# A change to a kernel

A Trainium2 kernel in raw Bass. Each change is traced through the code before it is run; then its result is given, and at the end why.

## The inputs

From the reference program:

~~~python
D_MODEL = 1024
BATCH = 1
SEQ = 256
DEPTH = 2
D_MIX = D_MODEL
HEAD_DIM = 64
RET_HEADS = 4
RET_WIDTH = RET_HEADS * HEAD_DIM
RET_CHUNK = 128
ROPE_BASE = 10000.0
NSA_HEADS = 8
NSA_KV_HEADS = 2
NSA_GROUP = NSA_HEADS // NSA_KV_HEADS
NSA_WIDTH = NSA_HEADS * HEAD_DIM
NSA_KV_WIDTH = NSA_KV_HEADS * HEAD_DIM
CMP_LEN = 32
CMP_STRIDE = 16
SEL_LEN = 64
N_SELECT = 16
WINDOW = 512
NSA_QBLOCK = 64
N_BRANCH = 3
FORCE_SCORE = 1.0e4
LRU_WIDTH = D_MIX - RET_WIDTH - NSA_WIDTH
LRU_BLOCKS = 4
LRU_BLOCK_DIM = LRU_WIDTH // LRU_BLOCKS
CONV_WIDTH = 4
LRU_C = 8.0
DEEPNORM_ALPHA = (2.0 * DEPTH) ** 0.25
DEEPNORM_BETA = (8.0 * DEPTH) ** -0.25
LN_EPS = 1e-5
IN_SIZES = (RET_WIDTH,) * 4 + (NSA_WIDTH,) + (NSA_KV_WIDTH,) * 6 + (NSA_WIDTH, NSA_HEADS * N_BRANCH, LRU_WIDTH, LRU_WIDTH)
D_IN = sum(IN_SIZES)
IN_SPLIT_POINTS = tuple(int(v) for v in np.cumsum(IN_SIZES)[:-1])
DEPTH_2 = 1
GRID_W = 64
CTX_LEN = 256
EPS = 1e-6
MLSTM_HEADS = 4
MLSTM_DH = 128
MLSTM_CHUNK = 128
def setup_inputs(seed=0):
    out = dict(first_inputs(seed))
    for name, value in second_inputs(seed + 1).items():
        if name != "x":
            out[name + "_2"] = value
    return out
def setup_inputs(seed=0):
    import zlib
    import numpy as np
    out = dict(_drawn_inputs(seed))
    spreads = {}
    factors = {'lru_b_a': 8.0,
     'lru_b_x': 8.0,
     'norm_mix_g_2': 3.138,
     'mlstm_norm_g_2': 16.994,
     'attn_q_norm_g_2': 8.0,
     'attn_k_norm_g_2': 8.0,
     'attn_sink_2': 8.0,
     'norm_ffn_g_2': 4.5}
    for name, (base, spread) in spreads.items():
        noise = np.random.default_rng([zlib.crc32(name.encode()), seed]).standard_normal(out[name].shape)
        drawn = base * np.exp(spread * noise) if base else spread * noise
        out[name] = __import__('jax').numpy.asarray(drawn.astype(out[name].dtype))
    for name, factor in factors.items():
        out[name] = (out[name] * factor).astype(out[name].dtype)
    return out
~~~

## The kernel

This version passes the check below. Parts that the changes do not touch are left out, as marked.

~~~python
import concourse.bass as bass
from concourse import mybir
from contextlib import ExitStack
import numpy as np
F32 = mybir.dt.float32
I32 = mybir.dt.int32
U32 = mybir.dt.uint32
ALU = mybir.AluOpType
ACT = mybir.ActivationFunctionType
AX = mybir.AxisListType
P = 128
D = 1024
KC = D // P
S = 256
TT = S // P
# ... lines 16 to 25 left out
MH = 4
# ... lines 27 to 44 left out
C_ID = 0
# ... lines 46 to 97 left out
    full = np.full((P, P), NEG)
# ... lines 99 to 102 left out
        at = C_MM + (d * TT + t) * 512
# ... lines 104 to 120 left out
def program(nc, a, out):
    ctx = ExitStack()
    sems = {}
    def sem(name):
        if name not in sems:
            sems[name] = ctx.enter_context(nc.semaphore(name))
        return sems[name]
    def sb(name, width, dt=F32):
        return ctx.enter_context(nc.sbuf_tensor(name, [P, width], dt))
    with ctx:
# ... lines 131 to 143 left out
        def take(n, at=None):
# ... lines 145 to 156 left out
        chunks += [("w2c", 0, 0), ("w2c", 0, 1), ("wo", 1, 0), ("ada", 0, 5), ("wo", 1, 1), ("w2", 0, 4)]
        chunks += [("w2", 0, 5), ("ada", 0, 6), ("w2", 0, 0), ("w2", 0, 2), ("ada", 0, 7), ("w2", 0, 1), ("w2", 0, 3)]
        for c in range(4):
            chunks += [("ada", 0, 8 + c), ("w2", 0, 6 + c)]
# ... lines 161 to 170 left out
        ident = const[:, C_ID:C_ID + P]
# ... lines 172 to 214 left out
        akv = take(4 * 256).rearrange("p (t c) -> p t c", t=4)
# ... lines 216 to 218 left out
        gate_rows = (gate_mix, gate_ffn)
# ... lines 220 to 226 left out
        mqT = take(MH * S).rearrange("p (h s) -> p h s", h=MH)
        mo_t = take(TT * 512).rearrange("p (t c) -> p t c", t=TT)
        aqT = take(4 * S).rearrange("p (r s) -> p r s", r=4)
        akT = take(512)
# ... lines 231 to 238 left out
        rows = [arena[0:8, rows_at + j * 512:rows_at + (j + 1) * 512] for j in range(8)]
        m_lat = aqT.rearrange("p r s -> p (r s)").rearrange("p (t c) -> p t c", t=TT)
# ... lines 241 to 355 left out
        fcol = take_small(2 * TT * 8).rearrange("p (d t c) -> p d t c", d=2, t=TT)
# ... lines 357 to 379 left out
        def full(eng, name):
            j = jobs[name]
            eng.wait_ge(bank_full[j.bank], j.nth + 1)
            return psum[j.bank]
        def free(ins, name):
            ins.then_inc(bank_free[jobs[name].bank], 1)
        def taken(eng, name):
            j = jobs[name]
            eng.wait_ge(bank_free[j.bank], j.nth + 1)
        w_full = [sem(f"w_full{s}") for s in range(NW + 2)]
        def width(chunk):
            if chunk[0] == "w1" and chunk[2] == 4:
                return KC * 280
            if chunk[0] == "w2" and chunk[2] == 2:
# ... lines 394 to 410 left out
        def _(pe):
            def job(name, kind="rot"):
                n = count[kind]
                count[kind] += 1
                bank, nth = (n % NBANK, n // NBANK) if kind == "rot" else (NBANK + n % NACC, n // NACC)
                jobs[name] = Done(bank, nth)
                if nth:
                    pe.wait_ge(bank_free[bank], nth)
                return psum[bank]
            def finish(ins, name):
                ins.then_inc(bank_full[jobs[name].bank], 1)
# ... lines 422 to 425 left out
            def w_used(chunk, name):
                chunk_last[chunk] = name
            def project(name, lhs, w, cols):
                bank = job(name)
# ... lines 430 to 432 left out
                finish(ins, name)
# ... lines 434 to 438 left out
            def context(n):
                if n < 4:
                    w = weights(("w2c", 0, 0)).rearrange("p (k c) -> p k c", k=KC)
                    bank = job(("mkc", n))
                    finish(project_t(bank, 0, w, n * P, hT[:, :, 0:S], S), ("mkc", n))
                    if n == 3:
                        w_used(("w2c", 0, 0), ("mkc", n))
                elif n < 8:
                    tt, half = divmod(n - 4, 2)
                    w = weights(("w2c", 0, 1)).rearrange("p (k c) -> p k c", k=KC)
                    project(("mvc", n), [hT[:, k, tt * P:(tt + 1) * P] for k in range(KC)], w[:, :, half * S:(half + 1) * S], S)
                    if n == 7:
                        w_used(("w2c", 0, 1), ("mvc", n))
                elif n < 10:
                    if n == 8:
                        pe.wait_ge(sem("in_small"), 64)
                    project(("wg", n - 8), [hT[:, k, (n - 8) * P:(n - 7) * P] for k in range(KC)], wg2, 16)
                else:
                    m, half = divmod(n - 10, 2)
                    pe.wait_ge(sem("g_diag"), m + 1)
                    bank = job(("gb", m, half))
                    finish(pe.matmul(bank[:, :], const[:, C_ONE:C_ONE + 1].to_broadcast([P, P]), g_diag[:, half * 512:(half + 1) * 512],
                                     start=True, stop=True), ("gb", m, half))
            def transposes(name, blocks):
                bank = job(name)
                for j, blk in enumerate(blocks):
                    rows_in = blk.ap[0][1]
                    cols = blk.ap[-1][1]
                    ins = pe.transpose(bank[0:cols, j * P:j * P + rows_in], blk, ident[0:rows_in, 0:rows_in])
                finish(ins, name)
# ... lines 469 to 472 left out
            for layer in range(DEPTH):
# ... lines 474 to 484 left out
                def query_rows(t):
                    if L == 0 and t == 0:
                        w = slot(("w1", 0, 1)).rearrange("p (k c) -> p k c", k=KC)
                        bank = job(("rqk", 0, 0))
# ... lines 489 to 494 left out
                        finish(ins, ("rqk", 0, 0))
# ... lines 496 to 498 left out
                def lru_columns(t):
                    w = weights(("w1", L, 0)).rearrange("p (k c) -> p k c", k=KC)
                    bank = job(("lxg", L, t))
                    for b in range(4):
                        ins = project_t(bank, b * P, w, b * P, xT[:, :, t * P:(t + 1) * P], P)
                    finish(ins, ("lxg", L, t))
# ... lines 505 to 513 left out
                w_used(("w1", L, 1), ("rqk", L, 1))
                w_used(("w1", L, 0), ("lxg", L, 1))
                w = weights(("w1", L, 2)).rearrange("p (k c) -> p k c", k=KC)
                for j in range(2):
                    bank = job(("q", L, j))
                    for b in range(2):
                        ins = project_t(bank, b * S, w, (2 * j + b) * P, xT, S)
                    finish(ins, ("q", L, j))
                w_used(("w1", L, 2), ("q", L, 1))
                w = weights(("w1", L, 3)).rearrange("p (k c) -> p k c", k=KC)
                for j, name in enumerate(("kcvc", "kskw")):
                    bank = job((name, L))
                    for b in range(2):
                        ins = project_t(bank, b * S, w, (2 * j + b) * P, xT, S)
                    finish(ins, (name, L))
                w_used(("w1", L, 3), ("kskw", L))
# ... lines 530 to 532 left out
                for n, name in enumerate(("lr", "li")):
                    bank = job((name, L))
# ... lines 535 to 540 left out
                    finish(ins, (name, L))
# ... lines 542 to 544 left out
                w_used(("w1", L, 4), ("vg", L, 1))
                w = weights(("cmp", L, 0)).rearrange("p (b l e) -> p b l e", b=2, l=CMP_L)
                taken(pe, ("kcvc", L))
                bank = job(("kc", L))
# ... lines 549 to 553 left out
                finish(ins, ("kc", L))
                vc_bank = [job(("vc", L, g)) for g in range(2)]
                for l in range(CMP_L):
                    for g in range(2):
# ... lines 558 to 560 left out
                        if l == CMP_L - 1:
                            finish(ins, ("vc", L, g))
                w_used(("cmp", L, 0), ("vc", L, 1))
# ... lines 564 to 570 left out
                for j, (s, t) in enumerate(((0, 0), (0, 1), (1, 1))):
                    two = [job(("rs", L, j, odd)) for odd in range(2)]
                    for n in range(2):
                        for odd in range(2):
# ... lines 575 to 577 left out
                            if n == 1:
                                finish(ins, ("rs", L, j, odd))
# ... lines 580 to 582 left out
                for t in range(TT):
                    two = [job(("nc", L, t, g)) for g in range(2)]
                    for h in range(4):
                        for g in range(2):
# ... lines 587 to 589 left out
                            if h == 3:
                                finish(ins, ("nc", L, t, g))
                project(("rvg", L, 1), [xT[:, k, P:2 * P] for k in range(KC)], w, 512)
                w_used(("w1", L, 5), ("rvg", L, 1))
# ... lines 594 to 596 left out
                for t in range(TT):
                    taken(pe, ("rvg", L, t))
                    bank = job(("ro", L, t))
# ... lines 600 to 605 left out
                    finish(ins, ("ro", L, t))
                taken(pe, ("kskw", L))
                def nsa_scores(p):
                    t, r = rounds[p]
                    nk = (t + 1) * P
                    for g in range(2):
                        half = slice(g * HD, (g + 1) * HD)
                        bank = job(("ns", L, 2 * p + g))
                        finish(pe.matmul(bank[:, 0:2 * nk].rearrange("p (b k) -> p b k", b=2),
# ... lines 615 to 622 left out
                def nsa_values(p):
                    t, r = rounds[p]
                    if r == 0:
                        job(("no", L, t), "acc")
                    bank = psum[jobs[("no", L, t)].bank]
                    for g in range(2):
                        taken(pe, ("nT", L, 2 * p + g))
                    last = 2 * (t + 1)
                    for n in range(last + 1):
                        for g in range(2):
                            half = slice(g * HD, (g + 1) * HD)
                            if n == 0:
                                v, weight = vc[0:CMP_N, half], cmpT[0:CMP_N, t, 4 * g + r, :]
                            else:
                                b, s = divmod(n - 1, t + 1)
                                v = nsa_v[:, s, b * P + g * HD:b * P + (g + 1) * HD]
                                weight = of_pair(probsT, p, g)[:, (n - 1) * P:n * P]
                            ins = pe.matmul(bank[half, r * P:(r + 1) * P], v, weight, start=(n == 0), stop=(n == last))
                    if r == 3:
                        finish(ins, ("no", L, t))
                def gate_columns_t(piece):
                    w = weights(("w1", L, 6)).rearrange("p (k c) -> p k c", k=KC)
                    bank = job(("ng", L, piece))
                    finish(project_t(bank, 0, w, piece * P, xT, S), ("ng", L, piece))
                    if piece == 3:
                        w_used(("w1", L, 6), ("ng", L, 3))
                def mixed_transposes(t):
                    pe.wait_ge(sem("y_ret"), TT * L + t + 1)
                    transposes(("yT", L, t), [y[:, t, j * P:(j + 1) * P] for j in range(2)])
                def first_rows(q):
                    if q == 0:
                        pe.wait_ge(sem("y_lru"), L + 1)
                        taken(pe, ("yT", L, 0))
                        taken(pe, ("no", L, 0))
                    w = weights(("wo", L, q // 2)).rearrange("p (k c) -> p k c", k=KC)
                    project(("wq", L, q), [yT[:, k, 0:P] for k in range(KC)], w[:, :, (q % 2) * S:(q % 2 + 1) * S], S)
                nsa_scores(0)
                nsa_scores(1)
                if L == DEPTH - 1:
                    pe.wait_ge(sem("ctx_rows"), 2)
                    for t in range(TT):
                        row_blocks("hc", hc_x, t)
                for t in range(TT):
                    pe.wait_ge(sem("cmp_scaled"), TT * L + t + 1)
                    for half in range(2):
                        bank = job(("cT", L, t, half))
                        for j in range(4):
                            ins = pe.transpose(bank[0:CMP_N, j * P:(j + 1) * P], cmp_s[:, t, 4 * half + j, :], ident)
                        finish(ins, ("cT", L, t, half))
                gate_columns_t(0)
                gate_columns_t(1)
                for g in range(2):
                    taken(pe, ("vc", L, g))
                for t in range(TT):
                    taken(pe, ("vg", L, t))
                    for half in range(2):
                        taken(pe, ("cT", L, t, half))
                for p in range(len(rounds)):
                    nsa_transposes(p)
                    if p + 2 < len(rounds):
                        nsa_scores(p + 2)
                    if p:
                        nsa_values(p - 1)
                    if p in (0, 1):
                        gate_columns_t(p + 2)
                    if L == DEPTH - 1 and p >= 2:
                        if p == 2:
                            for t in range(TT):
# ... lines 691 to 697 stand in the diff
                    if p == 7:
                        mixed_transposes(1)
                    if p >= 5:
                        first_rows(p - 5)
                nsa_values(len(rounds) - 1)
                first_rows(3)
                taken(pe, ("yT", L, 1))
                taken(pe, ("no", L, 1))
                for half in range(2):
                    w = weights(("wo", L, half)).rearrange("p (k c) -> p k c", k=KC)
                    project(("wo", L, half), [yT[:, k, P:2 * P] for k in range(KC)], w, 512)
                    w_used(("wo", L, half), ("wo", L, half))
            hlT = hT[:, :, S:2 * S]
# ... lines 711 to 716 stand in the diff
                    w = weights(("w2", 0, c)).rearrange("p (k c) -> p k c", k=KC)
                    project((name, t), [hlT[:, k, t * P:(t + 1) * P] for k in range(KC)], w, 512)
            for c, name in ((4, "aq"), (5, "mog")):
                w_used(("w2", 0, c), (name, 1))
            for tt in range(2, 4):
                project(("wg", tt), [hT[:, k, tt * P:(tt + 1) * P] for k in range(KC)], wg2, 16)
            w = weights(("w2", 0, 0)).rearrange("p (k c) -> p k c", k=KC)
            for j in range(2):
                bank = job(("mkl", j))
                for b in range(2):
                    ins = project_t(bank, b * S, w, (2 * j + b) * P, hlT, S)
                finish(ins, ("mkl", j))
            w_used(("w2", 0, 0), ("mkl", 1))
            for tt in range(4):
                taken(pe, ("wg", tt))
            for n, name in enumerate(("gi", "gf")):
                bank = job((name,))
                for tt in range(4):
                    ins = pe.transpose(bank[0:8, tt * P:(tt + 1) * P], gate_tok[:, tt, n * 8:(n + 1) * 8], ident)
                finish(ins, (name,))
            w = weights(("w2", 0, 2)).rearrange("p (k c) -> p k c", k=KC)
            for tt in range(4):
                project(("akv", tt), [hT[:, k, tt * P:(tt + 1) * P] for k in range(KC)], w, 256)
            w_used(("w2", 0, 2), ("akv", 3))
            w = weights(("w2", 0, 1)).rearrange("p (k c) -> p k c", k=KC)
            for tt in range(2, 4):
                project(("mv", tt), [hT[:, k, tt * P:(tt + 1) * P] for k in range(KC)], w, 512)
            w_used(("w2", 0, 1), ("mv", 3))
# ... lines 745 to 773 stand in the diff
                    half = slice(g * HD, (g + 1) * HD)
# ... lines 775 to 780 stand in the diff
                    transposes(("aT_", 2 * p + g), [soft[:, p % 2, g * 512 + j * P:g * 512 + (j + 1) * P] for j in range(4)])
            def attn_values(p):
                t, r = rounds[p]
                if r == 0:
                    job(("ao", t), "acc")
                bank = psum[jobs[("ao", t)].bank]
                for g in range(2):
                    taken(pe, ("aT_", 2 * p + g))
                for s in range(4):
                    for g in range(2):
                        half = slice(g * HD, (g + 1) * HD)
                        ins = pe.matmul(bank[half, r * P:(r + 1) * P], akv[:, s, P + g * HD:P + (g + 1) * HD],
                                        softT[:, p % 2, g * 512 + s * P:g * 512 + (s + 1) * P], start=(s == 0), stop=(s == 3))
                if r == 3:
                    finish(ins, ("ao", t))
            def branch_gate(n):
                c, t, q = n // 4, (n // 2) % 2, n % 2
                w = weights(("w2", 0, 6 + c)).rearrange("p (k c) -> p k c", k=KC)
                project(("gate", n), [hlT[:, k, t * P:(t + 1) * P] for k in range(KC)], w[:, :, q * S:(q + 1) * S], S)
                if n % 4 == 3:
                    w_used(("w2", 0, 6 + c), ("gate", n))
            def branch(name, src, half, t):
                wb = weights(("br", 0, half)).rearrange("p (k c) -> p k c", k=KC)
                k0 = 0 if name == "bm" else 4
                project((name, half, t), [src[:, k, t * P:(t + 1) * P] for k in range(4)], wb[:, k0:k0 + 4, :], 512)
            def key_rows(h):
                for d in range(2):
                    c = d * 4 + h
                    bank = job(("G", d, h))
                    finish(pe.matmul(bank[:, :], ident[0:8, c:c + 1].to_broadcast([8, P]), rows[5 + d],
                                     start=True, stop=True), ("G", d, h))
            def mlstm_scores(h):
                for t in range(TT):
# ... lines 814 to 821 stand in the diff
                    attn_scores(p + 2)
                if p:
                    attn_values(p - 1)
                if 1 <= p < 7:
                    branch_gate(2 * p - 2)
                    branch_gate(2 * p - 1)
                if p == 6:
                    for n in range(4):
                        taken(pe, ("mkc", n))
                        taken(pe, ("mvc", 4 + n))
                    for j in range(2):
                        taken(pe, ("mkl", j))
                        taken(pe, ("mv", 2 + j))
                        taken(pe, ("mq", j))
                    key_rows(0)
                if p == 7:
                    mlstm_scores(0)
                    key_rows(1)
            branch_gate(12)
            attn_values(len(rounds) - 1)
            def between(n):
                if n < 4:
                    branch_gate(12 + n)
                elif n < 8:
                    if n == 4:
                        for t in range(TT):
                            taken(pe, ("ao", t))
                    branch("ba", aT, (n - 4) // 2, n % 2)
            def mlstm_transposes(i):
                pe.wait_ge(sem("mlstm_s"), i + 1)
                transposes(("mT_", i), [probs2[:, i % 2, j * P:(j + 1) * P] for j in range(4)])
            def mlstm_values(i):
                h, t = mitems[i]
                if h == 0:
                    job(("mo", t), "acc")
                bank = psum[jobs[("mo", t)].bank]
                taken(pe, ("mT_", i))
                for s in range(4):
                    ins = pe.matmul(bank[:, h * P:(h + 1) * P], probs2T[:, i % 2, s * P:(s + 1) * P],
                                    mv[:, s, h * P:(h + 1) * P], start=(s == 0), stop=(s == 3))
                if h == MH - 1:
                    finish(ins, ("mo", t))
            for h in range(MH):
                for t in range(TT):
                    i = TT * h + t
                    mlstm_transposes(i)
                    if t == 0 and h + 2 < MH:
                        key_rows(h + 2)
                    between(i + 1)
                    mlstm_values(i)
                    if t == 0 and h + 1 < MH:
                        mlstm_scores(h + 1)
            def latent_transposes(t):
                pe.wait_ge(sem("m_lat"), t + 1)
                transposes(("mT", t), [m_lat[:, t, j * P:(j + 1) * P] for j in range(4)])
            def merged_transposes(t, half):
                pe.wait_ge(sem("mrg"), 2 * t + half + 1)
                transposes(("gT", t, half), [mrg[:, t, (4 * half + j) * P:(4 * half + j + 1) * P] for j in range(4)])
            def out_rows(half, t):
                w = weights(("wo2", 0, half)).rearrange("p (k c) -> p k c", k=KC)
                project(("wo2", half, t), [mrgT[:, k, t * P:(t + 1) * P] for k in range(KC)], w, 512)
                if t:
                    w_used(("wo2", 0, half), ("wo2", half, t))
            def key_scores(t, j):
                bank = job(("ps", t, j))
                for b in range(4):
                    l = 4 * j + b
                    ins = pe.matmul(bank[:, b * P:(b + 1) * P], pqT[:, l, t * P:(t + 1) * P], sub[:, l // 2, l % 2, :],
                                    start=True, stop=True)
                finish(ins, ("ps", t, j))
            def head_scores(h):
                taken(pe, ("pq0", h))
                bank = job(("ps0", h))
                for b in range(2):
                    ins = pe.matmul(bank[:, b * P:(b + 1) * P], pqT[:, 2 * h + b, 0:P], sub[:, h, b, :], start=True, stop=True)
                finish(ins, ("ps0", h))
# ... lines 898 to 900 left out
            def head_queries(h):
# ... lines 902 to 905 left out
                bank = job(("pq0", h))
                for b in range(2):
                    ins = project_t(bank, b * P, w, (2 * h + b) * P, xT[:, :, 0:P], P)
                finish(ins, ("pq0", h))
# ... lines 910 to 912 left out
            def queries(c, b, t):
# ... lines 914 to 917 left out
                finish(project_t(job(("pq", c, b, t)), 0, w, b * P, xT[:, :, t * P:(t + 1) * P], P), ("pq", c, b, t))
                if t and b == 3:
                    w_used(("pq", 0, c), ("pq", c, b, t))
# ... lines 921 to 938 left out
            for half in range(2):
                w_used(("br", 0, half), ("bm", half, 1))
# ... lines 941 to 955 left out
            for t in range(TT):
                sums_of = [job(("pv", t, half), "rot" if t else "acc") for half in range(2)]
                for n in range(EH * TOPK):
                    at = t * EH * TOPK + n
                    pe.wait_ge(sem("diag_ready"), at + 1)
                    for half in range(2):
                        ins = pe.matmul(sums_of[half][:, :], diag[:, at % NDIAG, :], v_row[slot_of[at]][:, half * 512:(half + 1) * 512],
                                        start=(n == 0), stop=(n == EH * TOPK - 1), skip_group_check=True)
                        if n == EH * TOPK - 1 and half == 0:
                            finish(ins, ("pv", t, 0))
# ... lines 966 to 977 left out
        def _(sp):
            sp.dma_start(x3[:, 0, :], a["x"][0:P, :]).then_inc(sem("in_x0"), 16)
            sp.dma_start(ident, a["const"][:, C_ID:C_ID + P]).then_inc(sem("in_ident"), 16)
            sp.dma_start(slot(("w1", 0, 1))[:, 0:SLOT // 2], a["w1"][0, 1][:, 0:SLOT // 2]).then_inc(sem("w_first"), 16)
            for chunk in loads:
# ... lines 983 to 1001 left out
                src = {"cmp": lambda: a["cmp"][L], "w1": lambda: a["w1b"][L] if c == 4 else a["w1"][L, c if c < 4 else c - 1],
                       "wo": lambda: a["wo"][L, c], "ada": lambda: a["ada"][ADA_ORDER[c]],
                       "w2": lambda: a["w2b"] if c == 2 else a["w2"][c if c < 2 else c - 1],
                       "w2c": lambda: a["w2"][c],
# ... lines 1006 to 1027 left out
                if chunk == ("w2", 0, 3):
# ... lines 1029 to 1037 left out
        def _(act):
# ... lines 1039 to 1042 left out
            def copy(dst, src, scale=1.0):
                return act.activation(dst, src, ACT.Copy, scale=scale)
            def gate_columns(tt):
                bank = full(act, ("wg", tt))
                free(copy(gate_tok[:, tt, :], bank[:, 0:16]), ("wg", tt))
# ... lines 1048 to 1054 left out
            def gate_diagonal(m):
                act.wait_ge(sem("ada_bias"), 2 + m)
                for k in range(KC):
                    ins = copy(g_diag[:, k * P:(k + 1) * P], ident, modT[:, 3 * m + 2, k, 0:1])
                ins.then_inc(sem("g_diag"), 1)
            def context(n):
                if n < 4:
                    bank = full(act, ("mkc", n))
                    free(copy(mkT[:, n, 0:S], bank[:, 0:S], K_SCALE), ("mkc", n))
                elif n < 8:
                    tt, half = divmod(n - 4, 2)
                    bank = full(act, ("mvc", n))
                    free(copy(mv[:, tt, half * S:(half + 1) * S], bank[:, 0:S]), ("mvc", n))
                elif n < 10:
                    gate_columns(n - 8)
                else:
                    m, half = divmod(n - 10, 2)
                    bank = full(act, ("gb", m, half))
                    free(copy(gate_rows[m][:, half * 512:(half + 1) * 512], bank[:, :]), ("gb", m, half))
                    if n == 11:
                        gate_diagonal(1)
# ... lines 1076 to 1080 left out
            for L in range(DEPTH):
                for t, half in ((0, 0), (0, 1), (1, 0)):
                    bank = full(act, ("xT", L, t, half))
                    free(copy(xT[:, 4 * half:4 * half + 4, t * P:(t + 1) * P], bank[:, :].rearrange("p (j s) -> p j s", j=4)),
# ... lines 1085 to 1092 left out
                for t in range(TT):
                    bank = full(act, ("lxg", L, t))
                    copy(lru_x[:, :, 3 + t * P:3 + (t + 1) * P], bank[:, 0:2 * P].rearrange("p (b s) -> p b s", b=2))
                    act.activation(tanh_buf[:, 0, t * 2 * P:(t + 1) * 2 * P], bank[:, 2 * P:4 * P], ACT.Tanh,
                                   scale=0.5).then_inc(sem("lg_tanh"), 1)
                for j in range(2):
                    bank = full(act, ("q", L, j))
                    free(copy(qT[:, 2 * j:2 * j + 2, :], bank[:, :].rearrange("p (b s) -> p b s", b=2), HD ** -0.5), ("q", L, j))
                bank = full(act, ("kskw", L))
                free(copy(kT, bank[:, :].rearrange("p (b s) -> p b s", b=2)), ("kskw", L))
# ... lines 1103 to 1108 left out
                for t in range(TT):
                    bank = full(act, ("vg", L, t))
                    copy(nsa_v[:, t, :], bank[:, 0:256])
# ... lines 1112 to 1114 left out
                    for t in range(TT):
                        act.activation(sq_out, hc_x[:, t, :].rearrange("p (k c) -> p k c", k=4), ACT.Square,
                                       accum_out=sumsq[:, t:t + 1]).then_inc(sem("rms_sq"), 1)
                        act.wait_ge(sem("rms_sq"), t + 1)
                bank = full(act, ("kc", L))
                free(copy(kcT, bank[:, 0:CMP_N]), ("kc", L))
                for g in range(2):
                    bank = full(act, ("vc", L, g))
                    free(copy(vc[0:CMP_N, g * HD:(g + 1) * HD], bank[0:CMP_N, 0:HD]), ("vc", L, g))
                act.wait_ge(sem("lru_la"), L + 1)
                act.activation(lru_a, lru_r, ACT.Exp).then_inc(sem("lru_a"), 1)
                act.activation(lru_t, lru_r, ACT.Tanh).then_inc(sem("lru_a"), 1)
                def value_gate(t):
                    bank = full(act, ("rvg", L, t))
                    copy(ret_v[:, t, :], bank[:, 0:S])
                    if t:
                        taken(act, ("lxg", L, 1))
                    act.activation(tanh_buf[:, 1 - t, 0:S], bank[:, S:2 * S], ACT.Tanh, scale=0.5).then_inc(sem("rg_tanh"), 1)
                value_gate(0)
                for t in range(TT):
                    bank = full(act, ("rT", L, t))
                    free(copy(retT[:, :, t * P:(t + 1) * P], bank[:, :].rearrange("p (j s) -> p j s", j=4)), ("rT", L, t))
                for t in range(TT):
                    act.wait_ge(sem("cmp_sub"), TT * L + t + 1)
                    act.activation(cmp_s[:, t, :, :], cmp_s[:, t, :, :], ACT.Exp).then_inc(sem("cmp_probs"), 1)
                value_gate(1)
                act.wait_ge(sem("lru_v"), L + 1)
                act.activation(lru_t, lru_t, ACT.Sqrt).then_inc(sem("lru_sq"), 1)
                def exps(p):
                    t, r = rounds[p]
                    nk = (t + 1) * P
                    for g in range(2):
                        i = 2 * p + g
                        bank = full(act, ("ns", L, i))
                        act.wait_ge(sem("nsa_max"), 16 * L + i + 1)
                        for b in range(2):
                            ins = act.activation(of_pair(probs, p, g)[:, b * nk:(b + 1) * nk], bank[:, b * nk:(b + 1) * nk],
                                                 ACT.Exp, bias=neg_max[:, i % 6, b:b + 1],
                                                 accum_out=sums[:, t, 4 * g + r, b + 1:b + 2])
                        free(ins, ("ns", L, i))
                def gate_tanh(piece):
                    bank = full(act, ("ng", L, piece))
                    taken(act, ("rvg", L, piece // 2))
                    act.activation(tanh_buf[:, 1 - piece // 2, (piece % 2) * S:(piece % 2 + 1) * S], bank[:, 0:S], ACT.Tanh,
                                   scale=0.5).then_inc(sem("ng_tanh"), 1)
                exps(0)
                exps(1)
                if L == DEPTH - 1:
                    act.wait_ge(sem("mix_gain"), 1)
                    for t in range(TT):
                        modulated("hc", t, 0, 0, 1, 0)
                for t in range(TT):
                    for half in range(2):
                        bank = full(act, ("cT", L, t, half))
                        free(copy(cmpT[0:CMP_N, t, 4 * half:4 * half + 4, :],
                                  bank[0:CMP_N, :].rearrange("p (j s) -> p j s", j=4)), ("cT", L, t, half))
                gate_tanh(0)
                gate_tanh(1)
                for p in range(len(rounds)):
                    bank = full(act, ("nT", L, 2 * p))
                    n = 2 * (rounds[p][0] + 1) * P
                    free(copy(of_pair(probsT, p, 0), bank[:, 0:n]), ("nT", L, 2 * p))
                    if p + 2 < len(rounds):
                        exps(p + 2)
                    if p in (0, 1):
                        gate_tanh(p + 2)
                    if L == DEPTH - 1 and p >= 2:
# ... lines 1182 to 1188 stand in the diff
                        bank = full(act, ("yT", L, t))
                        free(copy(yT[:, 0:2, t * P:(t + 1) * P],
                                  bank[:, 0:2 * P].rearrange("p (j s) -> p j s", j=2)), ("yT", L, t))
            for t in range(TT):
                act.wait_ge(sem("x_next"), TT * (DEPTH - 1) + t + 1)
                act.activation(hl[:, t, :], x3[:, t, :], ACT.Square, accum_out=sumsq[:, 2 + t:3 + t]).then_inc(sem("rms_sq"), 1)
                if t == 0:
                    for half in range(2):
                        modulated("hl", 0, half, 0, 0, S)
# ... lines 1198 to 1203 stand in the diff
                gate_columns(tt)
            for j in range(2):
                bank = full(act, ("mkl", j))
                free(copy(mkT[:, 2 * j:2 * j + 2, S:2 * S], bank[:, :].rearrange("p (b s) -> p b s", b=2), K_SCALE), ("mkl", j))
            for n, name in enumerate(("gi", "gf")):
                bank = full(act, (name,))
                free(act.activation(rows[n], bank[0:8, :], ACT.Identity, bias=par[0:8, V_MG + n:V_MG + n + 1]), (name,))
            taken(act, ("gf",))
            link(act.activation(rt_a[0:8, :], rows[1], ACT.Abs), "fgate_abs")
            act.activation(rt_a[0:8, :], rt_a[0:8, :], ACT.Exp, scale=-1.0).then_inc(sem("fgate_exp"), 1)
            for tt in range(4):
                bank = full(act, ("akv", tt))
                free(copy(akv[:, tt, :], bank[:, 0:256]), ("akv", tt))
            gate_diagonal(0)
            for tt in range(2, 4):
                bank = full(act, ("mv", tt))
# ... lines 1220 to 1237 stand in the diff
                    h = 4 * g + r
                    bank = full(act, ("as", 2 * p + g))
                    act.wait_ge(sem("attn_max"), 2 * p + g + 1)
                    free(act.activation(soft[:, p % 2, g * 512:(g + 1) * 512], bank[:, :], ACT.Exp, bias=nmA[:, t, h:h + 1],
                                        accum_out=den[:, t, h:h + 1]), ("as", 2 * p + g))
# ... lines 1243 to 1250 stand in the diff
                if p + 2 < len(rounds):
                    attn_exp(p + 2)
                if 1 <= p < 7:
                    branch_gate(2 * p - 2)
                    branch_gate(2 * p - 1)
            def mlstm_weights(h):
                act.wait_ge(sem("mlstm_mu"), h + 1)
                for j in range(4):
                    act.activation(dw[h % 2][j], dw[h % 2][j], ACT.Exp, bias=negmu_of[h % 2][:, j:j + 1]).then_inc(sem("mlstm_w"), 1)
                act.activation(flo_e_of[h % 2], flo_in_of[h % 2], ACT.Exp).then_inc(sem("mlstm_w"), 1)
            def squares(t):
                bank = full(act, ("mo", t))
                act.activation(dw[1][t], bank[:, :].rearrange("p (a c) -> p a c", a=2), ACT.Square).then_inc(sem("mlstm_sq"), 1)
            mlstm_weights(0)
            branch_gate(12)
            for h in range(MH):
                for t in range(TT):
                    i = TT * h + t
                    bank = full(act, ("mT_", i))
                    free(copy(probs2T[:, i % 2, :], bank[:, :]), ("mT_", i))
                    if i == 0:
                        mlstm_weights(1)
                    if i < 3:
                        branch_gate(13 + i)
                    if i == 6:
                        squares(0)
                if h + 2 < MH:
                    mlstm_weights(h + 2)
            squares(1)
            def latent(t):
                bank = full(act, ("mT", t))
                free(copy(mT[:, :, t * P:(t + 1) * P], bank[:, :].rearrange("p (j s) -> p j s", j=4)), ("mT", t))
            def merged(t):
                bank = full(act, ("gT", t, 0))
                free(copy(mrgT[:, 0:4, t * P:(t + 1) * P], bank[:, :].rearrange("p (j s) -> p j s", j=4)), ("gT", t, 0))
            def x1_squares(t):
                act.wait_ge(sem("x1"), t + 1)
                act.activation(h2[:, t, :], x3[:, t, :], ACT.Square, accum_out=sumsq[:, t:t + 1]).then_inc(sem("rms_sq"), 1)
            def key_scores(t, j):
                bank = full(act, ("ps", t, j))
                free(copy(score[:, t, 4 * j:4 * j + 4, :], bank[:, :].rearrange("p (b n) -> p b n", b=4)), ("ps", t, j))
                taken(act, ("ps", t, j))
                act.sem_inc(sem("scores"), 1)
            def choice_exp(head):
                act.wait_ge(sem("top_sub"), head + 1)
                s, e = (head % 2) * TOPK, (head % 2) * 4
                act.activation(bexp[:, s:s + TOPK], best[:, s:s + TOPK], ACT.Exp, bias=esum[:, e:e + 1],
                               accum_out=esum[:, e + 1:e + 2]).then_inc(sem("top_exp"), 1)
            def rows_back(t):
                for half in range(2):
                    bank = full(act, ("h2", t, half))
                    free(copy(h2[:, t, half * 512:(half + 1) * 512], bank[:, :]), ("h2", t, half))
            def queries(c, b, t):
                bank = full(act, ("pq", c, b, t))
                free(copy(pqT[:, 4 * c + b, t * P:(t + 1) * P], bank[:, 0:P]), ("pq", c, b, t))
            def head_queries(h):
                bank = full(act, ("pq0", h))
                free(copy(pqT[:, 2 * h:2 * h + 2, 0:P], bank[:, 0:2 * P].rearrange("p (b s) -> p b s", b=2)), ("pq0", h))
            def head_scores(h):
                bank = full(act, ("ps0", h))
                free(copy(score[:, 0, 2 * h:2 * h + 2, :], bank[:, 0:2 * P].rearrange("p (b n) -> p b n", b=2)), ("ps0", h))
                taken(act, ("ps0", h))
                act.sem_inc(sem("scores"), 1)
            latent(0)
            merged(0)
            latent(1)
            x1_squares(0)
# ... lines 1318 to 1328 left out
            for g, size in enumerate(sizes):
# ... lines 1330 to 1337 left out
                for r in range(size):
# ... lines 1339 to 1341 left out
                    act.activation(diag[:, (at + r) % NDIAG, :], ident, ACT.Copy, scale=wcur[:, w:w + 1]).then_inc(sem("diag_ready"), 1)
# ... lines 1343 to 1361 left out
        def _(dve):
# ... lines 1363 to 1673 left out
            log1p_half(rt_a[0:8, :], rt_b[0:8, :], rows[7], rows[2])
            link(ts(rows[1], rows[1], 0.0, ALU.min))
            link(stt(rows[2], rows[2], -2.0, rows[1], ALU.mult, ALU.add))
            link(dve.memset(rows[7], 0.0))
            link(dve.tensor_tensor_scan(rows[3], rows[2], rows[7], 0.0, ALU.add, ALU.add))
            link(dve.tensor_tensor_scan(rows[4][:, S - 1::-1], rows[2][:, S - 1::-1], rows[7][:, 0:S], 0.0, ALU.add, ALU.add))
            link(dve.tensor_tensor_scan(rows[4][:, 2 * S - 1:S - 1:-1], rows[2][:, 2 * S - 1:S - 1:-1], rows[7][:, 0:S],
                                        rows[4][:, 0:1], ALU.add, ALU.add))
            link(tt(rows[5], rows[0], rows[3], ALU.subtract))
            link(tt(rows[6], rows[0], rows[4], ALU.subtract), "gate_rows")
            add_bias(5, 6)
            for r in range(4):
                taken(dve, ("akv", r))
            dve.wait_ge(sem("in_small"), 64)
            rope_tmp = (rt_a, rt_b)
            k4 = akv[:, :, 0:P].rearrange("p t (n d) -> p t n d", n=2)
# ... lines 1690 to 1696 left out
            for t in range(TT):
                src = akv[:, 2 + t, 0:P].rearrange("p (n d) -> p n d", n=2)
                rope(src, src, 2, const[:, C_COSB + t * HD:C_COSB + (t + 1) * HD], const[:, C_SINB + t * HD:C_SINB + (t + 1) * HD],
                     (link, "ak" if t else "dve_step"))
# ... lines 1701 to 1744 left out
            def row_maxima(h):
# ... lines 1746 to 1757 left out
                ft = view(fcol, h, [[TT * 8 + 4, 2], [8, TT]])
# ... lines 1759 to 1763 left out
            for p in range(len(rounds)):
# ... lines 1765 to 1773 left out
                if p == 6:
                    taken(dve, ("fc",))
# ... lines 1776 to 2026 left out
def layout(i):
    f = {k: np.asarray(v) for k, v in i.items()}
    at = np.cumsum([0, 256, 256, 256, 256, 512, 128, 128, 128, 128, 128, 128, 512, 24, 256, 256])
# ... lines 2030 to 2068 left out
    at = np.cumsum([0, 512, 512, 512, 512, 16, 512, 128, 128, 1024, 1024])
    mq, mk, mv, mo, mg, aq, ak, av, gm, ga = [np.arange(p, q) for p, q in zip(at[:-1], at[1:])]
    mg = mg.reshape(2, 2, MH)
    order = np.concatenate([mk, mv, mq, aq, mo, gm[:512], ga[:512], gm[512:], ga[512:]])
    a["w2"] = pack(w[:, order], 9)
    a["w2b"] = pack(w[:, np.concatenate([ak, av])], 1)[0]
# ... lines 2075 to 2094 left out
~~~

## The check

Each version is built for the chip and then run in the instruction-level simulator with its race detector on. The run must end, and the outputs must be finite and agree with the reference within bounds. A version can fail by a data race, a semaphore race, a deadlock, NaN or inf, wrong values, a read of memory that it has not written, or a refusal by the build. The simulator fills memory that was never written with NaN and refuses most reads of bytes that still belong to an earlier tile. The race detector takes semaphore waits and drains, with what follows from them, as order. Queue order serves between TensorE's matmuls and transposes, except in the row-tile case below; on another engine it does not order a compute instruction's write after an earlier compute instruction's read, whatever the distance. It also counts as data races, when nothing orders them, two engines on one PSUM bank and 32-partition quadrant, reads included; two matmuls from different row tiles of one tiling mode into one bank and quadrant; and two Pool instructions in which different Q7 cores both read or both write the same 16 partitions, the cores being counted from each operand's start partition. A wait on an engine's compute instruction covers its earlier compute instructions. Most reads of SBUF or PSUM bytes last written under another tensor's name are refused, padding included.

## Change 1, to the kernel above

~~~diff
--- before.py
+++ after.py
@@ -691,7 +691,7 @@
                                 for half in range(2):
                                     taken(pe, ("hc", t, half))
                         for n in (2 * p - 4, 2 * p - 3):
-                            if n < 10:
+                            if n < 8:
                                 context(n)
                     if p == 4:
                         mixed_transposes(0)
@@ -711,6 +711,7 @@
             for t in range(TT):
                 pe.wait_ge(sem("h_rows"), t + 1)
                 row_blocks("hl", hl, t)
+                context(8 + t)
                 for half in range(2):
                     taken(pe, ("hl", t, half))
                 for c, name in ((4, "aq"), (5, "mog")):
@@ -745,29 +746,14 @@
             context(10)
             context(11)
             w = weights(("w2", 0, 3)).rearrange("p (k c) -> p k c", k=KC)
-            for j in range(2):
+            def mlstm_queries(j):
                 bank = job(("mq", j))
                 for b in range(2):
                     ins = project_t(bank, b * S, w, (2 * j + b) * P, hlT, S)
                 finish(ins, ("mq", j))
-            w_used(("w2", 0, 3), ("mq", 1))
-            context(12)
-            context(13)
-            pe.wait_ge(sem("ak"), 1)
-            transposes(("akT",), [akv[:, tt, 0:P] for tt in range(4)])
-            for t in range(TT):
+            def query_transposes(t):
                 pe.wait_ge(sem("aq"), t + 1)
                 transposes(("aqT", t), [aq[:, t, j * P:(j + 1) * P] for j in range(4)])
-            pe.wait_ge(sem("gate_rows"), 1)
-            bank = job(("fc",))
-            for d in range(2):
-                for t in range(TT):
-                    at = (d * TT + t) * 8
-                    ins = pe.transpose(bank[:, at:at + 8], rows[3 + d][:, S + t * P:S + (t + 1) * P], ident[0:8, 0:8])
-            finish(ins, ("fc",))
-            taken(pe, ("akT",))
-            taken(pe, ("aqT", 0))
-            taken(pe, ("aqT", 1))
             def attn_scores(p):
                 t, r = rounds[p]
                 for g in range(2):
@@ -775,6 +761,27 @@
                     bank = job(("as", 2 * p + g))
                     finish(pe.matmul(bank[:, :], aqT[half, r, t * P:(t + 1) * P], akT[half, :], start=True, stop=True),
                            ("as", 2 * p + g))
+            mlstm_queries(0)
+            pe.wait_ge(sem("ak"), 1)
+            transposes(("akT",), [akv[:, tt, 0:P] for tt in range(4)])
+            query_transposes(0)
+            taken(pe, ("akT",))
+            taken(pe, ("aqT", 0))
+            attn_scores(0)
+            attn_scores(1)
+            mlstm_queries(1)
+            w_used(("w2", 0, 3), ("mq", 1))
+            context(12)
+            context(13)
+            query_transposes(1)
+            pe.wait_ge(sem("gate_rows"), 1)
+            bank = job(("fc",))
+            for d in range(2):
+                for t in range(TT):
+                    at = (d * TT + t) * 8
+                    ins = pe.transpose(bank[:, at:at + 8], rows[3 + d][:, S + t * P:S + (t + 1) * P], ident[0:8, 0:8])
+            finish(ins, ("fc",))
+            taken(pe, ("aqT", 1))
             def attn_transposes(p):
                 pe.wait_ge(sem("attn_scaled"), p + 1)
                 for g in range(2):
@@ -814,8 +821,6 @@
                     bank = job(("qk", h, t))
                     finish(pe.matmul(bank[:, :], mqT[:, h, t * P:(t + 1) * P], mkT[:, h, :], start=True, stop=True),
                            ("qk", h, t))
-            attn_scores(0)
-            attn_scores(1)
             for p in range(len(rounds)):
                 attn_transposes(p)
                 if p + 2 < len(rounds):
@@ -1182,7 +1187,7 @@
                         if p == 2:
                             act.wait_ge(sem("y_lru"), DEPTH)
                         for n in (2 * p - 4, 2 * p - 3):
-                            if n < 10:
+                            if n < 8:
                                 context(n)
                     if p in (4, 7):
                         t = rounds[p][1] // 3
@@ -1198,6 +1203,7 @@
             for t in range(TT):
                 if t:
                     modulated("hl", 1, 0, 0, 0, S)
+                gate_columns(t)
                 bank = full(act, ("mog", t))
                 free(act.activation(mo_t[:, t, :], bank[:, :], ACT.Tanh, scale=0.5), ("mog", t))
             for tt in range(2, 4):
@@ -1220,18 +1226,6 @@
                 free(copy(mv[:, tt, :], bank[:, :]), ("mv", tt))
             context(10)
             context(11)
-            for j in range(2):
-                bank = full(act, ("mq", j))
-                free(copy(mqT[:, 2 * j:2 * j + 2, :], bank[:, :].rearrange("p (b s) -> p b s", b=2)), ("mq", j))
-            context(12)
-            context(13)
-            bank = full(act, ("akT",))
-            free(copy(akT, bank[:, :]), ("akT",))
-            for t in range(TT):
-                bank = full(act, ("aqT", t))
-                free(copy(aqT[:, :, t * P:(t + 1) * P], bank[:, :].rearrange("p (j s) -> p j s", j=4)), ("aqT", t))
-            bank = full(act, ("fc",))
-            free(copy(fcol.rearrange("p d t c -> p (d t c)"), bank[:, 0:2 * TT * 8]), ("fc",))
             def attn_exp(p):
                 t, r = rounds[p]
                 for g in range(2):
@@ -1243,8 +1237,24 @@
                 act.wait_ge(sem("sink_sub"), p + 1)
                 e = 2 * (p % 4)
                 act.activation(es[:, e:e + 2], es[:, e:e + 2], ACT.Exp).then_inc(sem("sink_exp"), 1)
+            def mlstm_queries(j):
+                bank = full(act, ("mq", j))
+                free(copy(mqT[:, 2 * j:2 * j + 2, :], bank[:, :].rearrange("p (b s) -> p b s", b=2)), ("mq", j))
+            def query_columns(t):
+                bank = full(act, ("aqT", t))
+                free(copy(aqT[:, :, t * P:(t + 1) * P], bank[:, :].rearrange("p (j s) -> p j s", j=4)), ("aqT", t))
+            mlstm_queries(0)
+            bank = full(act, ("akT",))
+            free(copy(akT, bank[:, :]), ("akT",))
+            query_columns(0)
             attn_exp(0)
             attn_exp(1)
+            mlstm_queries(1)
+            context(12)
+            context(13)
+            query_columns(1)
+            bank = full(act, ("fc",))
+            free(copy(fcol.rearrange("p d t c -> p (d t c)"), bank[:, 0:2 * TT * 8]), ("fc",))
             for p in range(len(rounds)):
                 bank = full(act, ("aT_", 2 * p))
                 free(copy(softT[:, p % 2, 0:512], bank[:, :]), ("aT_", 2 * p))
~~~

### Trace

1. The diff, hunk by hunk.
- PE, line 694: `if n < 8`, so the rounds of the last layer lose jobs `("wg",0)` and `("wg",1)`.
- PE, latent loop: `context(8 + t)` is added after `row_blocks("hl", hl, t)`. It uses a rotating bank, `in_small`, `hT` columns t*128.., and `wg2`.
- PE, line 745: the `mq` loop becomes `mlstm_queries(j)` and the `aqT` transposes become `query_transposes(t)`.
- PE, line 775: new order `mq0, akT, aqT0, as0..as3, mq1, gb(1,0), gb(1,1), aqT1, fc`.
- PE, line 814: the old calls of `attn_scores(0)` and `(1)` go.
- ACT, 1185: `n < 8`; 1203: `gate_columns(t)` is added before the `mog` copy.
- ACT, 1220 and 1243: the same reordering of `mq, akT, aqT, fc` around `attn_exp(0)` and `attn_exp(1)`.

2. Is any context item lost or doubled? With `(2p-4, 2p-3)`, p=2 gives 0,1; p=4 gives 4,5; p=5 gives 6,7; p=6 gives 8,9, now refused; p=7 gives 10,11, refused before too. Items 8 and 9 run once each in the latent loop on PE, and as `gate_columns(0)` and `(1)` on ACT. `w_used` at n==3 and n==7 still runs. `if n == 8: pe.wait_ge(sem("in_small"), 64)` still precedes every use of `wg2`, since wg2 and wg3 come later. Each name is created once. Closed.

3. Does `wg` read `hT` columns already written? `taken(pe, ("hc", t, half))` stays at p==2, earlier in the PE stream, and the later `akv` projections read those columns too. The `hl` rows go to columns 256..511 through `hlT = hT[:, :, S:2 * S]`. No new reader precedes its writer. Before the `gi` and `gf` transposes read `gate_tok`, `taken(pe, ("wg", tt))` for tt 0..3 still stands. Closed.

4. Do PE and ACT agree on the order in the latent loop? PE: hl00, hl01, wg0, aq0, mog0, hl10, hl11, wg1, aq1, mog1. ACT: both halves of hl at t=0, then wg0, mog0, the hl call for t=1, wg1, mog1. The ACT subsequence is in PE order. `context(8 + t)` stands before `taken(pe, ("hl", t, half))`, and `hl` is freed without needing wg. Closed for the printed lines.

5. Can bank rotation close a cycle there? NBANK is not printed. PSUM has 8 banks; pairs such as `("no", L, 0)` and `("no", L, 1)` suggest two accumulators and six rotating banks, so 6 is tried. Numbering hl00 as 0: hl11 (6) needs hl00 free, wg1 (7) needs hl01, aq1 (8) needs wg0, mog1 (9) needs aq0, wg2 (10) needs mog0. Previously wg2 was the job that needed aq0, so the constraint moves up to mog1.
ACT does nothing between mog1 and the old `gate_columns(2)`, so freeing aq0 could not have depended on an ACT step in that gap. Going backwards, wg0 needs wq2, aq0 needs wq3, mog0 needs wo0 and hl10 needs wo1. ACT already waits for `x_next` of both rows before its first mog, and PE waits `h_rows` before the hl blocks. None of these needs the later job. The DVE lines are left out, but no printed line closes a cycle.

6. The attention start on PE. `attn_scores(0)` reads `aqT[half, r, t * P:(t + 1) * P]` and `akT[half, :]`. Is t=0 for both p=0 and p=1? `t = rounds[p][1] // 3` used at p=4 and 7, and `r == 3` closing a row, fit rounds (0,0)..(0,3),(1,0)..(1,3). So p=0 and 1 read columns 0..127 only. `taken(pe, ("akT",))` and `taken(pe, ("aqT", 0))` stand before them. The first t=1 read is `attn_scores(4)`, called at p=2 of the loop, after `taken(pe, ("aqT", 1))`. Closed.

7. ACT's `query_columns(1)` writes `aqT[:, :, 128:256]` while the first scores read columns 0..127. The bytes are disjoint, so no order is needed. `akT` is whole before use: `ak` comes with the second latent rope, behind `taken(dve, ("akv", r))` for r 0..3. Closed.

8. Rotation in the new order, six banks: gb00 0, gb01 1, mq0 2, akT 3, aqT0 4, as0 5, as1 6 (needs gb00), as2 7 (gb01), as3 8 (mq0), mq1 9 (akT), gb10 10 (aqT0), gb11 11 (as0), aqT1 12 (as1), fc 13 (as2), aT_0 14 (as3). So gb11 waits for as0 to be freed by `attn_exp(0)`, which waits `attn_max` from DVE.
Does DVE need gb11, aqT1 or fc before giving that maximum? The printed `taken(dve, ("fc",))` is at p == 6. The `ak` rope precedes the round loop, and PE needs only `aq` value 2 for aqT1, a DVE-to-PE dependence. Lines 1701 to 1744 and 1765 to 1773 are left out; no printed line asks for a postponed item.

9. ACT order there: mq0, akT, aqT0, as0..as3, mq1, gb10, gb11, aqT1, fc. It equals the PE order. `attn_exp(p)` also waits `sink_sub` p+1; the two calls were consecutive before and remain so. `context(12)` waits `g_diag` 2, raised by `gate_diagonal(1)` when ACT runs `context(11)`, still ahead of `mlstm_queries(0)`. That call overwrites `g_diag` only after `full(act, ("gb", 0, 1))`. Closed.

10. What did the old order protect? `attn_exp(0)` and `(1)` now write `soft` while PE may still read `hlT` and the weights (mq1), `g_diag`, `aq[:, 1]` and `rows[3]`, `rows[4]`. Formerly those reads lay behind waits that ACT had passed. Whether `soft` shares bytes with any of them is in the left-out arena lines. `aqT`, `akT` and `mo_t` are separate `take` calls, but the place of `soft` and `aq` is not printed. The possibility stays open without evidence for it.

11. `fc` reads rows 3 and 4 after `gate_rows`. `fcol` is consumed behind `taken(dve, ("fc",))`. `mqT` is consumed after `taken(pe, ("mq", j))` at p == 6. Both stay valid.

12. `w_used(("w2", 0, 3), ("mq", 1))` now falls after four score jobs, so that slot is released later. Could a load waiting on it feed a maximum that mq1 itself waits for? mq1 needs akT free, not as0, and the slot is released once mq1 is done. The scores read no weights. No cycle appears.

13. PSUM sharing: the two heads' scores use separate jobs, hence separate banks, and each reuse waits for `bank_free`. The PSUM page of the Trainium skill makes one bank and quadrant the unit of collision; the per-job waits keep PE apart from the other engines there, and the wait on `attn_max` keeps ACT behind DVE. Operand shapes are unchanged.

14. Weighing: the orders match on both engines, and counts and semaphores are preserved. The riskiest new access is the score matmul beside the late write of `aqT` columns 128..255, closed by the disjoint columns and `taken(pe, ("aqT", 0))`. The remaining risk is the unprinted aliasing of `soft` and the unprinted DVE lines. The forecast is a pass.

Verdict before the run: it passes the check (chance of passing: 77 in 100).

### Result

The version passed the check. It also gave the right result on a Trainium2 chip.

## Why change 1 passed

A near version deadlocked:

~~~text
DeadlockException: Deadlock detected!
simulate(): machine quiescent with 64 timeline(s) still parked — deadlock:
  core 0 I-1765: parked on SemWait { wait: SyncWait { sync_type: semaphore, id: 108, ant_name: Some("bank_free0"), wait_mode: sem_ge_imm, wait_value: Some(31), wait_reg: None }, receive_overhead_ns: 29 }
[cut]
~~~

From that version to this one:

~~~diff
--- before.py
+++ after.py
@@ -1204,7 +1204,8 @@
                 if t:
                     modulated("hl", 1, 0, 0, 0, S)
+                gate_columns(t)
                 bank = full(act, ("mog", t))
                 free(act.activation(mo_t[:, t, :], bank[:, :], ACT.Tanh, scale=0.5), ("mog", t))
-            for tt in range(4):
+            for tt in range(2, 4):
                 gate_columns(tt)
             for j in range(2):
~~~

The fragile place is the latent loop, where PE now opens `("wg", t)` through `context(8 + t)` before `("aq", t)` and `("mog", t)`. Each `job` takes the next rotating bank and, when reusing one, runs `pe.wait_ge(bank_free[bank], nth)`. That code decides the case: a bank must be freed by work that does not need the job waiting for it.

NBANK is not printed. With six rotating banks, counting the first `hl` job as 0, `("wg", 0)` is 2 and `("aq", 1)` is 8, so the latter reuses the former's bank. With five the waiter is `("wg", 1)`, with seven `("mog", 1)`. In each case PE cannot finish `("mog", 1)` until `("wg", 0)` is freed. Here ACT runs `gate_columns(t)` before `full(act, ("mog", t))`, so it frees that bank on the first trip.

The near version lacked that line and drained all four gate jobs in `for tt in range(4)`, after the loop. ACT then needed `("mog", 1)` before freeing `("wg", 0)`, while PE needed the free bank to reach it. The message's `bank_free0` wait for 31 fits such a reuse wait, although `taken` waits on the same semaphores. It names neither engine nor job; that I-1765 is PE in this loop is likely from the code, not stated by the message. Moving `gate_columns(t)` inward removes the cycle. In the kernel before the change, both early gate jobs were drained in the NSA rounds.

The trace in hindsight. Steps 4 and 5 decided it: the first shows ACT taking `wg0` before `mog0`, the second lists "aq1 (8) needs wg0". Together they cover the near version's cycle, although step 14 ranks the `aqT` access as riskier. Step 5's six banks are a guess, since NBANK is left out, but five or seven give the same dependence. Steps 5, 8 and 10 also leaned on unprinted DVE and arena lines. The simulator run ended without deadlock or reported race, which settles the bank order, the `attn_max` chain and the `soft` aliasing for the check. The chip run gave the right result.

To carry over. When a job that draws from a rotating set of PSUM banks is moved on the producing engine, check that the consumer's drain moves with it, ahead of any wait on a job that needs the drained bank or stands behind one that does.
